# A change to a kernel

A Trainium2 kernel in raw Bass. Each change is traced through the code before it is run; then its result is given, and at the end why.

## The inputs

From the reference program:

~~~python
D_MODEL = 1024
BATCH = 1
SEQ = 256
DEPTH = 1
GRID_W = 64
CTX_LEN = 256
N_HEADS = 6
QK_NOPE_DIM = 128
QK_ROPE_DIM = 64
V_HEAD_DIM = 128
Q_LORA_RANK = 384
KV_LORA_RANK = 256
MLA_WIDTH = N_HEADS * V_HEAD_DIM
FOURIER_GROUPS = 4
FOURIER_GROUP_DIM = 64
FOURIER_WIDTH = FOURIER_GROUPS * FOURIER_GROUP_DIM
MIX_WIDTH = MLA_WIDTH + FOURIER_WIDTH
IN_PROJ_WIDTH = FOURIER_WIDTH + Q_LORA_RANK + KV_LORA_RANK + QK_ROPE_DIM
ROPE_BASE = 10000.0
Q_BLOCK = 128
N_EXPERTS = 32
TOP_K = 4
D_FF = 1024
SWIGLU_LIMIT = 7.0
SWIGLU_ALPHA = 1.702
EXPERT_BLOCK = 128
RMS_EPS = 1e-6
N_MOD = 6
D_A = D_MODEL // 2
GMLP_GROUPS = 4
GMLP_CHUNK = 128
D_B = D_MODEL // 2
CONV_WIDTH = 31
HEAD_DIM = 64
N_HEADS_2 = D_MODEL // 128
D_C = N_HEADS_2 * HEAD_DIM
MOBA_BLOCK = 256
MOBA_TOPK = 3
Q_CHUNK = 128
N_BRANCH = 3
D_BRANCH = 512
W_IN_COLS = 3 * D_A + 3 * D_B + 4 * D_C + N_BRANCH * D_MODEL
ALPHA = (2 * DEPTH) ** 0.25
BETA = (8 * DEPTH) ** -0.25
LN_EPS = 1e-5
DEPTH_3 = 2
N_MOD_3 = 9
def setup_inputs(seed=0):
    out = dict(first_inputs(seed))
    for name, value in second_inputs(seed + 1).items():
        if name != "x":
            out[name + "_2"] = value
    for name, value in third_inputs(seed + 2).items():
        if name != "x":
            out[name + "_3"] = value
    return out
def setup_inputs(seed=0):
    import zlib
    import numpy as np
    out = dict(_drawn_inputs(seed))
    spreads = {}
    factors = {'norm_ffn_post': 2.742,
     'norm_q_lat': 6.343,
     'b_gate': 8.0,
     'b_up': 8.0,
     'b_down': 8.0,
     'mod_b_3': 5.453,
     'norm_g_3': 3.539,
     'pool_scale_3': 6.277,
     'diff_lambda_3': 8.0,
     'diff_subln_g_3': 7.573}
    for name, (base, spread) in spreads.items():
        noise = np.random.default_rng([zlib.crc32(name.encode()), seed]).standard_normal(out[name].shape)
        drawn = base * np.exp(spread * noise) if base else spread * noise
        out[name] = jnp.asarray(drawn.astype(out[name].dtype))
    for name, factor in factors.items():
        out[name] = (out[name] * factor).astype(out[name].dtype)
    return out
~~~

## The kernel

This version passes the check below. Parts that the changes do not touch are left out, as marked.

~~~python
from contextlib import ExitStack, contextmanager
import concourse.bass as bass
import numpy as np
from concourse import mybir
F32 = mybir.dt.float32
F32R = mybir.dt.float32r
I32 = mybir.dt.int32
ALU = mybir.AluOpType
ACT = mybir.ActivationFunctionType
AX = mybir.AxisListType.X
P = 128
D = 1024
SEQ = 256
TT = SEQ // P
KT = D // P
RMS_EPS = 1e-6
LN_EPS = 1e-5
PIECE = 1024
H_MLA, NOPE, ROPE, VDIM = 6, 128, 64, 128
# ... lines 20 to 24 left out
SLOTS = 64
# ... lines 26 to 37 left out
VECTORS = [
    [("norm_attn_pre", 8), ("norm_ffn_pre", 8), ("norm_q_lat", 3), ("norm_kv_lat", 2)],
    [("conv_b_2", 4), ("cv_ln_g_2", 4), ("cv_ln_b_2", 4), ("norm_g_3", 48), ("diff_subln_g_3", 1)],
    [("mod_b_3", 144)], [("conv_w_2", 124)], [("b_gate", 256)], [("b_up", 256)],
]
CONDITIONS = ("c", "c_ctx", "c_3")
class Signal:
    def __init__(self, nc, name, unit=1):
        self.sem, self.unit = nc.alloc_semaphore(name=name), unit
        self.sent, self.seen, self.turn, self.base = 0, {}, 0, 0
    def up(self):
        self.sent += self.unit
        return self.sem, self.unit
    def own(self, back=0):
        return self.sem, self.turn + (self.sent - back * self.unit)
    def next(self, eng, n=1):
        who = eng.engine
        self.seen[who] = self.seen.get(who, self.base) + n * self.unit
        return self.sem, self.turn + self.seen[who]
    def passed(self, eng, n):
        self.next(eng, n)
    def catch_up(self, eng, back=0):
        self.seen[eng.engine] = self.sent - back * self.unit
    def ahead(self, n=1):
        return self.sem, self.base + n * self.unit
# ... lines 63 to 65 left out
        before = [(s.sent, s.seen.get(eng.engine, s.base)) for s, _ in per_turn]
# ... lines 67 to 77 left out
class Core:
    def __init__(self, ctx, nc, ins, out):
        self.nc, self.ins, self.out, self.ctx = nc, ins, out, ctx
        self.bank = [ctx.enter_context(nc.psum_tensor(f"bank{b}", [P, 512], F32)) for b in range(8)]
        self.filled = [Signal(nc, f"filled{b}") for b in range(8)]
        self.emptied = [Signal(nc, f"emptied{b}") for b in range(8)]
        sb = lambda name, shape: ctx.enter_context(nc.sbuf_tensor(name, shape, F32))
        self.stage_signals = []
        self.x = sb("x", [P, TT, D])
        self.hT = sb("hT", [P, KT, SEQ])
        self.ident = sb("ident", [P, P])
        self.ones = sb("ones", [P, P])
        self.vec, n = {}, 0
        for group in VECTORS:
# ... lines 92 to 94 left out
        self.cols = sb("cols", [P, n])
        self.cact = sb("cact", [P, KT])
        self.sq = sb("sq", [P, TT, 2])
        self.spare_column = sb("spare_column", [P, 1])
    def hold(self, name, shape):
        return self.ctx.enter_context(self.nc.sbuf_tensor(name, shape, F32, side="right"))
    def load_root(self, act):
        self.nc.scalar.activation(self.spare_column[:], self.ones[:, 0:1], ACT.Sqrt)
    def warm(self, pe, b, n):
        for _ in range(n):
            self.nc.tensor.matmul(self.bank[b][:, 0:P], self.ones[:], self.ones[:], start=True, stop=True)
# ... lines 106 to 109 left out
    def first_w_in_2(self, sp):
        w_in = self.ins["w_in_2"].rearrange("(k p) n -> p k n", p=P)
# ... lines 112 to 114 left out
    def column(self, name, at=0, n=1):
        a = self.vec[name] + at
        return self.cols[:, a:a + n]
    def claim(self, pe, b):
        if self.filled[b].sent:
            pe.wait_ge(self.emptied[b].sem, self.filled[b].turn + self.filled[b].sent)
    def read(self, eng, b):
        return self.emptied[b].sem, self.filled[b].turn + self.filled[b].seen[eng.engine]
    def copied(self, pe, *banks):
        for b in banks:
            pe.wait_ge(self.emptied[b].sem, self.filled[b].turn + self.filled[b].sent)
class Stage:
    def __init__(self, core, name):
        self.core, self.nc, self.name, self.ctx = core, core.nc, name, ExitStack()
# ... lines 129 to 135 left out
    def sb(self, name, shape, dtype=F32):
        return self.ctx.enter_context(self.nc.sbuf_tensor(f"{self.name}_{name}", shape, dtype))
    def sem(self, name, unit=1):
        signal = Signal(self.nc, f"{self.name}_{name}", unit)
        self.core.stage_signals.append(signal)
        return signal
    def landed(self, name):
# ... lines 143 to 158 stand in the diff
        self.zeroed, self.conditioned = st.sem("pad_zeroed"), st.sem("conditioned")
    def sync_conditions(self, sp):
        for k, name in enumerate(CONDITIONS):
# ... lines 162 to 177 stand in the diff
    def scalar(self, act):
        nc, core = self.nc, self.core
        act.wait_ge(*self.c_in.next(act, len(CONDITIONS)))
        act.wait_ge(*self.zeroed.next(act))
        for k in range(2):
# ... lines 183 to 202 stand in the diff
        for h in range(2):
            o = slice(h * half, (h + 1) * half)
            if first and j == 0 and bias is not None:
                op = vec.scalar_tensor_tensor(dst[:, o], src[:, j, o], c[:, j:j + 1], bias[:, o], ALU.mult, ALU.add)
# ... lines 207 to 215 left out
class SideSums:
    def __init__(self, st, w, first, n_pieces, acc, n_turns, slot=None, bias=None):
        self.st, self.rows, self.acc, self.first = st, KT // 2, acc, first
        self.per_turn = n_pieces // n_turns
        self.n_pieces, self.before, self.n_turns = n_pieces, n_pieces % n_turns, n_turns
# ... lines 221 to 223 left out
        self.w_in = [st.landed(f"side_in{s}") for s in range(2)]
        self.w_used = [st.sem(f"side_used{s}") for s in range(2)]
        self.step = st.sem("side_step")
        self.b_row, self.bias = bias, None
        self.b_in, self.zeroed = st.landed("side_b_in"), st.sem("side_zeroed")
# ... lines 229 to 232 left out
    def gpsimd(self, pool, ready=None):
# ... lines 234 to 268 left out
class Norm:
    def __init__(self, st, x, hT, scale=None, shift=None, tag="", normalise=False, xn=None,
                 squared=False):
        self.st, self.x, self.hT, self.scale, self.shift = st, x, hT, scale, shift
        self.normalise, self.squared = normalise or scale is not None, squared
        self.sum_sq = st.sem(f"sum_sq{tag}")
        self.total, self.root = st.sem(f"total{tag}"), st.sem(f"root{tag}")
        self.normed = st.sem(f"normed{tag}")
        self.inv = st.sem(f"inv{tag}")
        self.hT_dve, self.hT_act = st.sem(f"hT_dve{tag}"), st.sem(f"hT_act{tag}")
        if self.normalise:
            self.xn = st.sb(f"xn{tag}", [P, TT, D]) if xn is None else xn
            self.small = st.sb(f"small{tag}", [P, 4 * TT])
        else:
            self.xn = x
    def scalar(self, act):
        self.scalar_rows(act)
        self.scalar_columns(act)
# ... lines 287 to 297 left out
        nc, core = self.st.nc, self.st.core
# ... lines 299 to 311 left out
    def vector(self, dve):
        self.vector_rows(dve)
        self.vector_columns(dve)
    def vector_rows(self, dve):
        vec = self.st.nc.vector
# ... lines 317 to 332 left out
        nc, core = self.st.nc, self.st.core
# ... lines 334 to 346 left out
    def tensor(self, pe, wait=True):
        nc, core = self.st.nc, self.st.core
# ... lines 349 to 364 left out
class RmsResidual:
    def __init__(self, st, banks, row, y, junk):
        self.st, self.banks, self.row, self.y, self.junk = st, banks, row, y, junk
        self.small = st.sb("post_small", [P, 4, TT])
        self.sq = st.sb("post_sq", [P, TT, 2])
        self.squared, self.total, self.root, self.inv, self.added = [st.sem(f"post_{n}") for n in (
            "squared", "total", "root", "inv", "added")]
# ... lines 372 to 375 left out
    def scalar(self, act):
        core, run = self.st.core, self.st.nc.scalar.activation
        core.load_root(act)
        for t, n, b, o in self.parts():
            act.wait_ge(*core.filled[b].next(act))
            run(self.junk[:, t, o], core.bank[b][:], ACT.Square, accum_out=self.sq[:, t, n:n + 1])\
                .then_inc(*self.squared.up())
            if n:
                act.wait_ge(*self.total.next(act))
                run(self.small[:, 1, t:t + 1], self.small[:, 0, t:t + 1], ACT.Sqrt, scale=1.0 / D)\
                    .then_inc(*self.root.up())
        squares_of_x(core, act, self.added, self.banks)
    def vector(self, dve):
        core, vec, small = self.st.core, self.st.nc.vector, self.small
        for t, n, b, o in self.parts():
# ... lines 391 to 400 left out
            dve.wait_ge(*core.read(dve, b))
            vec.tensor_tensor(core.x[:, t, o], core.x[:, t, o], self.y[:, t, o], ALU.add).then_inc(*self.added.up())
def squares_of_x(core, act, added, banks):
    for t in range(TT):
        for n in range(2):
            act.wait_ge(*added.next(act))
            core.nc.scalar.activation(core.bank[banks[2 * t + n]][:], core.x[:, t, n * 512:(n + 1) * 512], ACT.Square,
                                      accum_out=core.sq[:, t, n:n + 1])
def mla(core):
    nc, ins = core.nc, core.ins
    tab = ins["tables"]
    with Stage(core, "mla") as st:
        win = st.sb("win", [P, KT * D])
        w_in = win[:, 0:KT * W_IN1].rearrange("p (k n) -> p k n", n=W_IN1)
        w_out = win[:, :].rearrange("p (k n) -> p k n", n=D)
        wq = st.sb("wq", [P, QT, H_MLA * (NOPE + ROPE)])
        wkv = st.sb("wkv", [P, KVT, H_MLA * (NOPE + VDIM)])
        wf = st.sb("wf", [P, 2, P])
        tabs = st.sb("tabs", [P, AT["upper"] - AT["cos1"]])
# ... lines 420 to 426 stand in the diff
        brows = st.sb("brows", [P, 512])
        sums = st.sb("sums", [P, 2, 2 * PIECE])
        sums_in = st.landed("sums_in")
        pre = {name: core.column(name, 0, KT) for name in ("norm_attn_pre", "norm_ffn_pre")}
        def load_chunk(sp, c):
            pair, j = c // KT, c % KT
            sp.dma_start(wm[c % RING][:], ins["w_mod"].rearrange("(p j) n -> p j n", j=KT)
                         [:, j, pair * 2 * PIECE:(pair + 1) * 2 * PIECE]).then_inc(*wm_in[c % RING].up())
        def use_chunk(pe, j):
            b = 4
            pe.wait_ge(*wm_in[j % RING].next(pe))
            if j == 0:
                core.claim(pe, b)
            for g in range(4):
                last = nc.tensor.matmul(core.bank[b][32 * g:32 * g + 32, :], core.cpad[:, j, :],
                                        wm[j % RING][:, g * 512:(g + 1) * 512], start=j == 0, stop=j == KT - 1)
            last.then_inc(*(core.filled[b] if j == KT - 1 else wm_used[j % RING]).up())
# ... lines 444 to 452 left out
        def turn_rows(pe, b):
            for j in range(4):
                last = nc.tensor.transpose(core.bank[b][:, j * P:(j + 1) * P], brows[:, j * P:(j + 1) * P],
                                           core.ident[:])
            last.then_inc(*core.filled[b].up())
        def mod_columns(b, piece, which):
# ... lines 459 to 489 stand in the diff
                for pair in range(2):
                    sp.dma_start(sums[0:1, pair, :], ins["b_mod"][4 * pair + 4:4 * pair + 8, :]
                                 .rearrange("(o a) n -> o (a n)", o=1)).then_inc(*sums_in.up())
# ... lines 493 to 518 stand in the diff
            def _(dve):
# ... lines 520 to 561 stand in the diff
            wide = TT * (FOUR + Q_RANK + KV_RANK)
            lat = s1.sb("lat", [P, wide + TT * KV_RANK])
            px = lat[:, 0:wide].rearrange("p (t n) -> p t n", t=TT)
            pc = lat[:, wide:].rearrange("p (t n) -> p t n", t=TT)
# ... lines 566 to 573 left out
            mixT = s1.sb("mixT", [P, KT, SEQ])
            kT = [s1.sb(f"kT{i}", [P, 2 * SEQ]) for i in range(2)]
# ... lines 576 to 580 left out
            apost = ctx_hT[:].rearrange("p k n -> p (k n)")[:, 0:D]
            hidden = core.hT[:].rearrange("p k n -> p (k n)").rearrange("p (t d) -> p t d", t=TT)
            post = RmsResidual(s1, (3, 4, 5, 6), apost, hidden, ctx_x)
            w_out_in, gain_in = s1.landed("w_out_in"), s1.landed("gain_in")
# ... lines 585 to 590 stand in the diff
            SC = float(NOPE + ROPE) ** -0.5
            latents = [px[:, t, FOUR:FOUR + Q_RANK] for t in range(TT)] + \
                      [px[:, t, FOUR + Q_RANK:] for t in range(TT)] + [pc[:, t, :] for t in range(TT)]
            BLOCKS = [(i, t) for t in range(TT) for i in range(2)]
            wq_heads = wq[:].rearrange("p k (h c) -> p k h c", c=NOPE + ROPE)
            wm_used_early = [w.sent - w.seen.get(nc.sync.engine, 0) for w in wm_used]
            at = {}
            def fill(last, b, what):
                last.then_inc(*core.filled[b].up())
                at[what] = b, core.filled[b].sent
            def ready(eng, what):
                b, n = at[what]
                eng.wait_ge(core.filled[b].sem, n)
                return core.bank[b]
            def free(what):
                return core.emptied[at[what][0]].up()
            def taken(eng, *whats):
                for what in whats:
                    b, n = at[what]
                    eng.wait_ge(core.emptied[b].sem, n)
# ... lines 611 to 616 stand in the diff
                    wm_used[s].passed(sp, wm_used_early[s])
# ... lines 618 to 645 stand in the diff
                        last = nc.tensor.matmul(bank[7][:, t * 256:(t + 1) * 256], ctx_hT[:, k, t * P:(t + 1) * P],
                                                w_in[:, k, FOUR + Q_RANK:FOUR + Q_RANK + KV_RANK],
                                                start=k == 0, stop=k == KT - 1)
                fill(last, 7, "pc")
                pe.wait_ge(*small_in.next(pe, 7))
# ... lines 651 to 822 left out
            def _(dve):
# ... lines 824 to 827 left out
                def chunks(count):
                    for _ in range(count):
                        add_chunk(dve, next(todo))
                def take_px(t):
                    src = ready(dve, ("px", t, 0))
                    vec.tensor_copy(px[:, t, 0:448], src[:, 0:448]).then_inc(*free(("px", t, 0)))
                def normalise(first, end, sizes):
                    dve.wait_ge(*lat_sq.next(dve, end - first))
                    for a, b, size in sizes:
                        op = vec.tensor_scalar(stat[:, 6 + a:6 + b], stat[:, a:b], 1.0 / size, RMS_EPS, ALU.mult, ALU.add)
                    op.then_inc(*lat_mean.up())
                    dve.wait_ge(*lat_root.next(dve))
                    vec.reciprocal(stat[:, 18 + first:18 + end], stat[:, 12 + first:12 + end]).then_inc(*lat_inv.up())
                    dve.wait_ge(*lat_inv.own())
# ... lines 842 to 851 stand in the diff
                vec.tensor_copy(pc, src[:].rearrange("p (t n) -> p t n", t=TT)).then_inc(*free("pc"))
                for g in range(2):
                    src = ready(dve, ("dft", g))
                    vec.tensor_copy(fa[:, g, :], src[:]).then_inc(*free(("dft", g)))
                normalise(4, 6, ((4, 6, KV_RANK),))
                dve.wait_ge(*small_in.next(dve, 7))
                taken(dve, "kr")
                src = ready(dve, "kr_turned")
                vec.tensor_tensor(rot[:, 1, :], src[:, 0:SEQ], sin, ALU.mult).then_inc(*free("kr_turned"))
# ... lines 861 to 864 left out
                for b, fs in ((2, (0, 1)), (3, (2,))):
# ... lines 866 to 869 left out
                    op.then_inc(*free(("qlT", b)))
# ... lines 871 to 894 left out
                def finish(p):
                    for i, t in BLOCKS:
                        n = (2 * p + i) * TT + t
                        taken(dve, ("scores", p, i, t))
                        vec.reciprocal(soft[:, 3, n:n + 1], soft[:, 2, n:n + 1]).then_inc(*step.up())
                        dve.wait_ge(*step.own())
                        vec.tensor_scalar(prob[i][:, t, :], prob[i][:, t, :], soft[:, 3, n:n + 1], None, ALU.mult)\
                            .then_inc(*normed.up())
                def take_out(p):
                    src = ready(dve, ("out", p))
                    vec.tensor_copy(mixT[:, 2 * p:2 * p + 2, :], src[:].rearrange("p (i n) -> p i n", i=2))\
                        .then_inc(*free(("out", p)))
                chunks(3)
                take_q(0)
                take_v(0)
                rotate(0)
# ... lines 911 to 919 stand in the diff
                rotate(1)
                take_v(3)
                chunks(2)
# ... lines 923 to 934 left out
                vec.scalar_tensor_tensor(core.mod1[:, 5, :], src[:, KT:2 * KT], 1.0, pre["norm_ffn_pre"],
                                         ALU.add, ALU.mult).then_inc(*free("columns"))
# ... lines 937 to 945 left out
            def _(act):
                run = nc.scalar.activation
                def squares(first, end):
                    for i in range(first, end):
                        junk = kT[i % 2][:, 0:latents[i].shape[-1]]
                        if i >= 2:
                            act.wait_ge(*lat_sq.own(1))
                        run(junk, latents[i], ACT.Square, accum_out=stat[:, i:i + 1]).then_inc(*lat_sq.up())
# ... lines 954 to 962 stand in the diff
                for rows in range(2):
                    for half in range(2):
                        op = run(kr[rows * ROPE:(rows + 1) * ROPE, half * SEQ:(half + 1) * SEQ],
# ... lines 966 to 971 stand in the diff
                gain = core.column("norm_kv_lat", 0, KVT)
                for f in range(KVT):
                    src = ready(act, ("kvT", f))
                    run(kvT[:, f, :], src[:], ACT.Identity, scale=gain[:, f:f + 1]).then_inc(*free(("kvT", f)))
                def keys(h):
                    src = ready(act, ("keys", h))
                    run(kT[h % 2][:], src[:], ACT.Copy).then_inc(*free(("keys", h)))
                def take_v(t):
                    src = ready(act, ("v", t, 0))
                    run(v[:, t, 0:3 * VDIM], src[:, 0:3 * VDIM], ACT.Copy).then_inc(*free(("v", t, 0)))
                def exponents(p):
                    for i, t in BLOCKS:
                        n = (2 * p + i) * TT + t
                        act.wait_ge(*top.next(act))
                        run(prob[i][:, t, :], core.bank[at["scores", p, i, t][0]][:], ACT.Exp, bias=soft[:, 1, n:n + 1],
                            scale=SC, accum_out=soft[:, 2, n:n + 1]).then_inc(*free(("scores", p, i, t)))
# ... lines 988 to 1015 left out
class FirstItem:
    def __init__(self, st):
        self.h_rows = st.sb("h_rows", [P, TT, D])
        self.choice = st.sb("choice", [P, TT, SLOTS])
        self.x_rows, self.xs = st.sb("x_rows", [P, 512]), st.sb("xs", [P, KT * SLOTS])
        self.slot_no = st.sb("slot_no", [P, 2 * SLOTS])
        self.bd = st.sb("bd", [E, D])
        self.post = st.sb("post", [P, D])
        self.bias_in, self.post_in = st.landed("bias_in"), st.landed("post_in")
def adjacent(j):
    first = j // ROWS * ROWS * P + j % ROWS
    return slice(first, first + (P - 1) * ROWS + 1, ROWS)
def route(core, item, gatesT, info, first_slot, expert_of, weights_of, n_items, ends_of, weights):
    nc, ins = core.nc, core.ins
    N = ITEMS + 1
    with Stage(core, "route") as st:
# ... lines 1032 to 1034 left out
        w_in, b_in, small_in = st.landed("w_in"), st.landed("b_in"), st.landed("small_in")
# ... lines 1036 to 1040 left out
        some, need, neg_top, total, inv = [st.sb(n, [P, TT]) for n in ("some", "need", "neg_top", "total", "inv")]
        rounds, ends, past = [st.sb(n, [P, E]) for n in ("rounds", "ends", "past")]
        over_by = st.sb("over_by", [P, E, 4])
        column = st.sb("column", [P, 3])
        diagonal = st.sb("diagonal", [P, 2, N])
        owner = st.sb("owner", [P, N])
        step, topped, exped, gated, masked, chosen, listed = [st.sem(n) for n in (
            "step", "topped", "exped", "gated", "masked", "chosen", "listed")]
# ... lines 1049 to 1224 left out
    def __init__(self, st):
        self.nc, self.ins, self.parts = st.nc, st.core.ins, KT // ROWS
        self.raw = [st.sb(f"raw{i}", [P, ROWS, D]) for i in range(3 * self.parts)]
        self.landed = [st.sem(f"landed{i}").sem for i in range(3 * self.parts)]
    def load(self, sp, which, m, free=None):
        which = which if not isinstance(which, int) else slice(which, which + 1)
# ... lines 1231 to 1237 left out
def experts_tiled(core, item, y, gatesT, info, first_slot, expert_of, weights_of, n_items, ends_of, weights):
    nc, ins = core.nc, core.ins
    PARTS, C, HALF = KT // ROWS, 512, 64
    PIECES = 3 * PARTS
    raw, landed = weights.raw, weights.landed
# ... lines 1243 to 1246 left out
        gate, up, sig, act_s = [st.sb(n, [P, KT * SLOTS]) for n in ("gate", "up", "sig", "act_s")]
# ... lines 1248 to 1254 left out
        sem = lambda n: st.sem(n).sem
# ... lines 1256 to 1263 left out
        own = sem("own")
# ... lines 1265 to 1268 left out
        tiles = lambda a: a[:].rearrange("p (j h s) -> p j h s", h=2, s=SLOTS)
# ... lines 1270 to 1305 left out
            def up(e, expert):
                after(pe, u_taken, e)
                product(expert, 1, U, lambda kt: tiles(xs)[:, kt % 4, kt // 4, :])
# ... lines 1309 to 1475 left out
    nc, ins = core.nc, core.ins
# ... lines 1477 to 1487 left out
        core.ring = core.hold("ring", [P, 2, 4096])
        core.slot_in = [Signal(nc, f"slot_in{s}", 16) for s in range(2)]
        experts_tiled(core, item, y, gatesT, info, first_slot, expert_of, weights_of, n_items, ends_of, weights)
def second(core):
    nc, ins = core.nc, core.ins
    tab = ins["tables"]
    with Stage(core, "second") as st:
        pT = core.big
        A_U, A_V, A_G, B_VAL, B_GLU, B_G, C_Q, C_K, C_V, C_G, MERGE = range(0, 44, 4)
        tiles = lambda a, n=4: pT[:, a:a + n, :]
# ... lines 1498 to 1506 left out
        rows = st.sb("rows", [P, 3, 512])
# ... lines 1508 to 1527 left out
        S = {n: st.sem(n) for n in ("padded", "sig_glu", "conv", "silu_a", "silu_b", "silu_c", "var", "dev",
                                       "av_ready", "step", "z_ready", "neg_top", "exped", "prob_ready",
                                       "centred", "squared", "chan_var", "chan_dev", "scaled", "cv_ready", "yb_ready",
                                       "mixed", "out_var", "out_dev", "added")}
        slopes = [2.0 ** -(8.0 * (h + 1) / H2) for h in range(H2)]
        SC = DH2 ** -0.5
        block = st.block()
        w_in = ins["w_in_2"].rearrange("(k p) n -> p k n", p=P)
# ... lines 1536 to 1915 left out
    def __init__(self, core):
        flat = core.big[:].rearrange("p a b -> p (a b)")
        self.ins = core.ins
        self.wgu = flat[:, 0:8192].rearrange("p (s m k n) -> p s m k n", s=2, m=2, k=KT)
        self.wd = flat[:, 8192:12288].rearrange("p (s f n) -> p s f n", s=2, f=2)
        self.spare = flat[:, 12288:16384]
        self.gu_in = [Signal(core.nc, f"gu_in{s}", 16) for s in range(2)]
        self.wd_in = [Signal(core.nc, f"wd_in{s}", 16) for s in range(2)]
# ... lines 1924 to 1939 left out
class Seven:
    ORDER = ("p1", "p2", "p4", "p5", "p6", "p7", "p3")
    HALF = KT // 2
    def __init__(self, st, hT, turned, sums):
        self.st, self.nc, self.hT, self.t, self.s = st, st.nc, hT, turned, sums
        self.t_ready, self.summed, self.p1_ready = [st.sem(n) for n in ("t_ready", "summed", "p1_ready")]
        self.step = st.sem("seven_step")
    def vector_tokens(self, dve):
        core, half = self.st.core, self.HALF
# ... lines 1949 to 1961 left out
        half, s = self.HALF, self.s
# ... lines 1963 to 1971 left out
        core, half, t, s, hT = self.st.core, self.HALF, self.t, self.s, self.hT
        block = lambda f, r: lambda m, k: w[:, m, half * r + k, f * P:(f + 1) * P]
        total = lambda i: lambda m, k: s[:, i, m, k, :]
# ... lines 1975 to 1979 left out
        tokens, sums = {"p4": 3, "p7": 1}, {"p5": 1, "p6": 2, "p3": 1}
# ... lines 1981 to 1998 left out
    def scalar(self, act, out):
        core = self.st.core
        act.wait_ge(*core.filled[4].next(act))
        self.nc.scalar.activation(out[:, 0, :, 0:P], core.bank[4][:, 0:2 * P].rearrange("p (m n) -> p m n", m=2),
                                  ACT.Copy).then_inc(*self.p1_ready.up())
    def vector(self, dve, out, u):
        core, vec, step = self.st.core, self.nc.vector, self.step
# ... lines 2006 to 2028 left out
def ffn(core, layer, which, scale, shift, gate, beside=None, following=None, early=None, finish=()):
    nc, ins = core.nc, core.ins
# ... lines 2031 to 2044 left out
        wd_used, silu_ready, act_ready, step, added = [st.sem(n) for n in (
            "wd_used", "silu_ready", "act_ready", "step", "added")]
# ... lines 2047 to 2054 left out
        sums = beside and beside[3]
# ... lines 2056 to 2088 left out
            def up(s, first=False):
                pe.wait_ge(*gu_in[s].next(pe, 2))
                seven.tensor(pe, wgu[:, s], first)
# ... lines 2092 to 2229 left out
def residual(core, dve, gate, junk, added, banks=range(4)):
# ... lines 2231 to 2239 left out
    def __init__(self, core, st):
        self.core, self.ins = core, core.ins
        G = len(WINDOWS)
        self.means, self.means_in = st.sb("pool_means", [P, TT, G, SEQ]), st.landed("means_in")
# ... lines 2244 to 2314 left out
def diff_attention(core, wqk, qk_in, scale, shift, gate):
    nc, ins = core.nc, core.ins
    SC = DH3 ** -0.5
# ... lines 2318 to 2816 left out
~~~

## The check

Each version is built for the chip and then run in the instruction-level simulator with its race detector on. The run must end, and the outputs must be finite and agree with the reference within bounds. A version can fail by a data race, a semaphore race, a deadlock, NaN or inf, wrong values, a read of memory that it has not written, or a refusal by the build. The simulator fills memory that was never written with NaN and refuses most reads of bytes that still belong to an earlier tile.

## Change 1, to the kernel above

~~~diff
--- before.py
+++ after.py
@@ -143,16 +143,37 @@
         return self.sem(name, 16)
     def block(self):
         return self.ctx.enter_context(self.nc.Block())
+class RowTiles:
+    def __init__(self, core, st, groups, home):
+        self.core, self.tiles = core, []
+        for group in groups:
+            total, first = sum(r for _, r in group), core.vec[group[0][0]]
+            for a in range(0, total, P):
+                n = len(self.tiles)
+                self.tiles.append((home[:, n, :], st.landed(f"rows{n}"), min(P, total - a), first + a, group, a))
+    def sync(self, sp):
+        for tile, landed, rows, _, group, a in self.tiles:
+            r = 0
+            if len(group) == 1:
+                src = self.core.ins[group[0][0]]
+                sp.dma_start(tile[0:rows, :], src[a:a + rows, :]).then_inc(*landed.up())
+            else:
+                for name, n in group:
+                    sp.dma_start(tile[r:r + n, :], self.core.ins[name]).then_inc(*landed.up())
+                    r += n
+    def tensor(self, pe, b, first, end):
+        at = self.tiles[first][3]
+        for tile, landed, rows, column, group, _ in self.tiles[first:end]:
+            pe.wait_ge(*landed.next(pe, len(group)))
+            last = self.core.nc.tensor.transpose(self.core.bank[b][:, column - at:column - at + rows], tile[0:rows, :],
+                                                 self.core.ident[0:rows, 0:rows])
+        return last
+    def columns(self, first, end):
+        return self.tiles[first][3], self.tiles[end - 1][3] + self.tiles[end - 1][2]
 class Constants:
     def __init__(self, core, st):
         self.core, self.nc, self.ins = core, core.nc, core.ins
-        self.tiles = []
-        for group in VECTORS:
-            total, first = sum(r for _, r in group), core.vec[group[0][0]]
-            for a in range(0, total, P):
-                rows = min(P, total - a)
-                self.tiles.append((st.sb(f"rows{len(self.tiles)}", [P, P]), st.landed(f"rows{len(self.tiles)}"), rows,
-                                   first + a, group, a))
+        self.rows = RowTiles(core, st, VECTORS[:1], st.sb("rows", [P, 1, P]))
         self.ident_in = st.landed("ident_in")
         self.c_in = st.landed("c_in")
         self.craw = st.sb("craw", [P, len(CONDITIONS), KT])
@@ -162,16 +183,6 @@
             sp.dma_start(self.craw[:, k, :], self.ins[name]).then_inc(*self.c_in.up())
         sp.dma_start(self.core.ident[:], self.ins["tables"][:, AT["ident"]:AT["ident"] + P])\
             .then_inc(*self.ident_in.up())
-    def sync_rows(self, sp):
-        for tile, landed, rows, _, group, a in self.tiles:
-            r = 0
-            if len(group) == 1:
-                src = self.ins[group[0][0]]
-                sp.dma_start(tile[0:rows, :], src[a:a + rows, :]).then_inc(*landed.up())
-            else:
-                for name, n in group:
-                    sp.dma_start(tile[r:r + n, :], self.ins[name]).then_inc(*landed.up())
-                    r += n
     def gpsimd(self, pool):
         self.nc.gpsimd.memset(self.core.ones[:], 1.0)
         self.nc.gpsimd.memset(self.core.cpad[:], 0.0).then_inc(*self.zeroed.up())
@@ -183,20 +194,13 @@
             nc.scalar.activation(core.cpad[:, :, k], self.craw[:, k, :], ACT.Silu).then_inc(*self.conditioned.up())
         nc.scalar.activation(core.cact[:], self.craw[:, 2, :], ACT.Silu)
     def tensor(self, pe):
-        nc, core = self.nc, self.core
-        for n, (tile, landed, rows, _, group, _) in enumerate(self.tiles):
-            b = 5 + n % 3
-            pe.wait_ge(*landed.next(pe, len(group)))
-            core.claim(pe, b)
-            nc.tensor.transpose(core.bank[b][:, 0:rows], tile[0:rows, :], core.ident[0:rows, 0:rows])\
-                .then_inc(*core.filled[b].up())
+        self.core.claim(pe, 5)
+        self.rows.tensor(pe, 5, 0, 1).then_inc(*self.core.filled[5].up())
     def vector(self, dve):
-        nc, core = self.nc, self.core
-        for n, (_, _, rows, first, _, _) in enumerate(self.tiles):
-            b = 5 + n % 3
-            dve.wait_ge(*core.filled[b].next(dve))
-            nc.vector.tensor_copy(core.cols[:, first:first + rows], core.bank[b][:, 0:rows])\
-                .then_inc(*core.emptied[b].up())
+        first, end = self.rows.columns(0, 1)
+        dve.wait_ge(*self.core.filled[5].next(dve))
+        self.nc.vector.tensor_copy(self.core.cols[:, first:end], self.core.bank[5][:, 0:end - first])\
+            .then_inc(*self.core.emptied[5].up())
 def add_rows(dve, signal, c, src, dst, first=True, before=(None, None), bias=None):
     vec, half, done = dve, PIECE // 2, list(before)
     for j in range(src.shape[1]):
@@ -420,7 +424,8 @@
         table = lambda name: tabs[:, AT[name] - AT["cos1"]:AT[name] - AT["cos1"] + TABLES[name]]
         ctx_x = st.sb("ctx_x", [P, TT, D])
         ctx_hT = st.sb("ctx_hT", [P, KT, SEQ])
-        small_in, w_in_in = st.landed("small_in"), st.landed("w_in_in")
+        small_in, w_in_in = st.landed("small_in"), [st.landed(f"w_in_in{i}") for i in range(2)]
+        ctx_in = st.landed("ctx_in")
         RING = 3
         wm = [st.sb(f"wm{i}", [P, 2 * PIECE]) for i in range(RING)]
         wm_in, wm_used = [[st.landed(f"wm_in{i}") for i in range(RING)], [st.sem(f"wm_used{i}") for i in range(RING)]]
@@ -459,31 +464,34 @@
             return core.bank[b][:].rearrange("p (j q h r) -> p q r h j", j=4, q=2, h=2)[:, piece, which]
         by_half = lambda a: a.rearrange("p (h j) -> p h j", h=2)
         with Stage(core, "mla_norm") as s0:
-            x_in, ctx_in, brows_in = s0.landed("x_in"), s0.landed("ctx_in"), s0.landed("brows_in")
+            x_in, brows_in = s0.landed("x_in"), s0.landed("brows_in")
             prep = Constants(core, s0)
             nx = Norm(s0, core.x, core.hT, normalise=True)
-            nctx = Norm(s0, ctx_x, ctx_hT, tag="c", normalise=True)
-            zeroed, rows_ready, step, columns = [s0.sem(n) for n in ("zeroed", "rows_ready", "step", "columns")]
+            zeroed, sums_zeroed, columns = [s0.sem(n) for n in ("zeroed", "sums_zeroed", "columns")]
             block = s0.block()
             @block.sync
             def _(sp):
                 prep.sync_conditions(sp)
                 sp.dma_start(core.x[:], ins["x"]).then_inc(*x_in.up())
                 load_chunk(sp, 0)
-                sp.dma_start(ctx_x[:], ins["ctx"]).then_inc(*ctx_in.up())
-                load_chunk(sp, 1)
-                prep.sync_rows(sp)
-                load_chunk(sp, 2)
                 sp.wait_ge(*zeroed.next(sp))
                 for which in range(2):
                     sp.dma_start(brows[which:P:32, :], ins["b_mod"][0:4, :]).then_inc(*brows_in.up())
+                load_chunk(sp, 1)
+                prep.rows.sync(sp)
+                load_chunk(sp, 2)
                 for c in range(RING, KT):
                     sp.wait_ge(*wm_used[c % RING].next(sp))
                     load_chunk(sp, c)
-                sp.dma_start(w_in, ins["w_in"].rearrange("(k p) n -> p k n", p=P)).then_inc(*w_in_in.up())
+                for i in range(2):
+                    sp.dma_start(w_in[:, 4 * i:4 * i + 4, :],
+                                 ins["w_in"].rearrange("(k p) n -> p k n", p=P)[:, 4 * i:4 * i + 4, :])\
+                        .then_inc(*w_in_in[i].up())
+                sp.dma_start(ctx_x[:], ins["ctx"]).then_inc(*ctx_in.up())
                 sp.dma_start(tabs[:], tab[:, AT["cos1"]:AT["upper"]]).then_inc(*small_in.up())
                 sp.dma_start(wq[:], ins["w_q_up"].rearrange("(k p) n -> p k n", p=P)).then_inc(*small_in.up())
                 sp.dma_start(wkv[:], ins["w_kv_up"].rearrange("(k p) n -> p k n", p=P)).then_inc(*small_in.up())
+                sp.wait_ge(*sums_zeroed.next(sp))
                 for g in range(4):
                     o = (g % 2) * 64
                     sp.dma_start(wf[o:o + 64, g // 2, o:o + 64], ins["w_fourier"][g]).then_inc(*small_in.up())
@@ -493,26 +501,21 @@
             @block.gpsimd
             def _(pool):
                 prep.gpsimd(pool)
+                nc.gpsimd.memset(brows[:], 0.0).then_inc(*zeroed.up())
                 nc.gpsimd.memset(wf[:], 0.0)
-                nc.gpsimd.memset(sums[:], 0.0)
-                nc.gpsimd.memset(brows[:], 0.0).then_inc(*zeroed.up())
+                nc.gpsimd.memset(sums[:], 0.0).then_inc(*sums_zeroed.up())
             def modulated(eng, first, run):
-                eng.wait_ge(*columns.next(eng, 3))
-                eng.wait_ge(*core.emptied[5].ahead(len(prep.tiles) // 3 + 1))
-                for hT, m in ((core.hT, 0), (ctx_hT, 2)):
-                    for j in range(first, first + 4):
-                        run(hT[:, j, :], core.mod1[:, m + 1, j:j + 1], core.mod1[:, m, j:j + 1])
+                eng.wait_ge(*columns.next(eng, 2))
+                for j in range(first, first + 4):
+                    run(core.hT[:, j, :], core.mod1[:, 1, j:j + 1], core.mod1[:, 0, j:j + 1])
             @block.scalar
             def _(act):
                 prep.scalar(act)
                 act.wait_ge(*x_in.next(act))
                 nx.scalar(act)
-                act.wait_ge(*ctx_in.next(act))
-                nctx.scalar(act)
-                for n in (nx, nctx):
-                    act.wait_ge(*n.hT_act.own())
+                act.wait_ge(*nx.hT_act.own())
                 for b in (2, 3):
-                    act.wait_ge(*core.emptied[b].ahead(2))
+                    act.wait_ge(*core.emptied[b].ahead(1))
                 modulated(act, 4, lambda a, scale, shift: nc.scalar.activation(a, a, ACT.Identity, scale=scale,
                                                                                 bias=shift))
             @block.vector
@@ -520,42 +523,38 @@
                 dve.wait_ge(*x_in.next(dve))
                 nx.vector(dve)
                 prep.vector(dve)
-                dve.wait_ge(*ctx_in.next(dve))
-                nctx.vector(dve)
                 for b in (0, 1):
-                    dve.wait_ge(*core.emptied[b].ahead(2))
-                for n in (nx, nctx):
-                    dve.wait_ge(*n.hT_dve.own())
+                    dve.wait_ge(*core.emptied[b].ahead(1))
+                dve.wait_ge(*nx.hT_dve.own())
                 dve.wait_ge(*brows_in.next(dve, 2))
-                for b in (5, 6, 7):
-                    dve.wait_ge(*core.read(dve, b))
+                dve.wait_ge(*core.read(dve, 5))
                 dve.wait_ge(*core.filled[4].next(dve))
                 nc.vector.tensor_tensor(brows[:], core.bank[4][:], brows[:], ALU.add)\
                     .then_inc(*core.emptied[4].up())
                 dve.wait_ge(*core.filled[5].next(dve))
-                for which in range(2):
+                def columns_of(which):
                     nc.vector.tensor_copy(by_half(core.mod1[:, 2 * which, :]), mod_columns(5, 0, which))\
                         .then_inc(*columns.up())
-                    op = nc.vector.scalar_tensor_tensor(by_half(core.mod1[:, 2 * which + 1, :]), mod_columns(5, 1, which),
-                                                        1.0, by_half(pre["norm_attn_pre"]), ALU.add, ALU.mult)
-                    op.then_inc(*(core.emptied[5] if which else columns).up())
+                    return nc.vector.scalar_tensor_tensor(by_half(core.mod1[:, 2 * which + 1, :]),
+                                                          mod_columns(5, 1, which), 1.0, by_half(pre["norm_attn_pre"]),
+                                                          ALU.add, ALU.mult)
+                columns_of(0).then_inc(*columns.up())
                 modulated(dve, 0, lambda a, scale, shift: nc.vector.tensor_scalar(a, a, scale, shift, ALU.mult, ALU.add))
+                columns_of(1).then_inc(*core.emptied[5].up())
             @block.tensor
             def _(pe):
                 pe.wait_ge(*prep.ident_in.next(pe))
                 pe.wait_ge(*prep.conditioned.next(pe, 2))
                 use_chunk(pe, 0)
-                nx.tensor(pe)
+                nx.tensor(pe, wait=False)
                 use_chunk(pe, 1)
                 prep.tensor(pe)
-                use_chunk(pe, 2)
-                nctx.tensor(pe)
-                for c in range(3, KT):
+                for c in range(2, KT):
                     use_chunk(pe, c)
+                core.warm(pe, 7, 4)
                 core.copied(pe, 4)
                 core.claim(pe, 5)
                 turn_rows(pe, 5)
-                core.copied(pe, 7)
                 core.warm(pe, 7, 9)
         with Stage(core, "mla_heads") as s1:
             PAIRS = H_MLA // 2
@@ -585,6 +584,10 @@
             kr_done = s1.sem("kr_done")
             lat_sq, lat_mean, lat_root, lat_inv = [s1.sem(f"lat_{n}") for n in ("sq", "mean", "root", "inv")]
             lat_done = s1.sem("lat_done")
+            ctx_sq, ctx_total, ctx_root, ctx_inv, ctx_normed = [s1.sem(f"ctx_{n}") for n in (
+                "sq", "total", "root", "inv", "normed")]
+            ctx_stat = s1.sb("ctx_stat", [P, 10])
+            late_rows = RowTiles(core, s1, VECTORS[1:], mixT[:].rearrange("p k n -> p (k n)").rearrange("p (i n) -> p i n", n=P))
             q_ready = s1.sem("q_ready")
             top, normed = s1.sem("top"), s1.sem("normed")
             step = s1.sem("step")
@@ -611,6 +614,7 @@
             block = s1.block()
             @block.sync
             def _(sp):
+                late_rows.sync(sp)
                 for c in range(KT, KT + RING):
                     load_chunk(sp, c)
                 for s in range(RING):
@@ -618,28 +622,47 @@
                 for c in range(KT + RING, 3 * KT):
                     sp.wait_ge(*wm_used[c % RING].next(sp))
                     load_chunk(sp, c)
-                sp.wait_ge(*core.filled[5].ahead(1))
-                sp.wait_ge(*core.filled[7].ahead(1))
+                sp.wait_ge(*core.filled[5].ahead(2))
+                sp.wait_ge(*core.filled[7].ahead(2))
                 sp.dma_start(apost, ins["norm_attn_post"].partition_broadcast(P)).then_inc(*gain_in.up())
                 sp.dma_start(w_out, ins["w_out"].rearrange("(k p) n -> p k n", p=P)).then_inc(*w_out_in.up())
             @block.tensor
             def _(pe):
                 bank = core.bank
-                pe.wait_ge(*w_in_in.next(pe))
-                for t in range(TT):
-                    for n in range(2):
-                        b = 2 * t + n
-                        core.claim(pe, b)
-                        for k in range(KT):
-                            last = nc.tensor.matmul(bank[b][:, 0:448], core.hT[:, k, t * P:(t + 1) * P],
-                                                    w_in[:, k, n * 448:(n + 1) * 448], start=k == 0, stop=k == KT - 1)
-                        fill(last, b, ("px", t, n))
+                for half in range(2):
+                    pe.wait_ge(*w_in_in[half].next(pe))
+                    for t in range(TT):
+                        for n in range(2):
+                            b = 2 * t + n
+                            if half == 0:
+                                core.claim(pe, b)
+                            for k in range(4 * half, 4 * half + 4):
+                                last = nc.tensor.matmul(bank[b][:, 0:448], core.hT[:, k, t * P:(t + 1) * P],
+                                                        w_in[:, k, n * 448:(n + 1) * 448], start=k == 0, stop=k == KT - 1)
+                            if half:
+                                fill(last, b, ("px", t, n))
+                        if half and t == 0:
+                            for b in range(4, 8):
+                                core.claim(pe, b)
+                            for u in range(TT):
+                                pe.wait_ge(*ctx_normed.next(pe))
+                                for b in range(4, 8):
+                                    for h in range(2):
+                                        j = 2 * (b - 4) + h
+                                        last = nc.tensor.transpose(bank[b][:, h * SEQ + u * P:h * SEQ + (u + 1) * P],
+                                                                   ctx_x[:, u, j * P:(j + 1) * P], core.ident[:])
+                                    if u:
+                                        fill(last, b, ("ctx", b))
+                taken(pe, *[("ctx", b) for b in range(4, 8)])
                 core.claim(pe, 5)
                 for k in range(KT):
                     for s, src in enumerate((core.hT, ctx_hT)):
                         last = nc.tensor.matmul(bank[5][s * ROPE:(s + 1) * ROPE, 0:SEQ], w_in[:, k, W_IN1 - ROPE:W_IN1],
                                                 src[:, k, :], start=k == 0, stop=k == KT - 1)
                 fill(last, 5, "kr")
+                for b, first, end in ((4, 0, 4), (6, 4, 8)):
+                    core.claim(pe, b)
+                    fill(late_rows.tensor(pe, b, first, end), b, ("rows", b))
                 core.claim(pe, 7)
                 for t in range(TT):
                     for k in range(KT):
@@ -842,10 +865,25 @@
                     for i in range(first, end):
                         vec.tensor_scalar(latents[i], latents[i], stat[:, 18 + i:19 + i], None, ALU.mult)\
                             .then_inc(*lat_done.up())
+                dve.wait_ge(*ctx_sq.next(dve, 4))
+                vec.scalar_tensor_tensor(ctx_stat[:, 4:6], ctx_stat[:, 0:2], RMS_EPS * D, ctx_stat[:, 2:4], ALU.add, ALU.add)\
+                    .then_inc(*ctx_total.up())
+                dve.wait_ge(*ctx_root.next(dve))
+                vec.reciprocal(ctx_stat[:, 8:10], ctx_stat[:, 6:8]).then_inc(*ctx_inv.up())
+                dve.wait_ge(*ctx_inv.own())
+                for t in range(TT):
+                    vec.tensor_scalar(ctx_x[:, t, :], ctx_x[:, t, :], ctx_stat[:, 8 + t:9 + t], None, ALU.mult)\
+                        .then_inc(*ctx_normed.up())
                 take_px(0)
+                for b in (5, 7):
+                    src = ready(dve, ("ctx", b))
+                    for h in range(2):
+                        j = 2 * (b - 4) + h
+                        op = vec.tensor_scalar(ctx_hT[:, j, :], src[:, h * SEQ:(h + 1) * SEQ], core.mod1[:, 3, j:j + 1],
+                                               core.mod1[:, 2, j:j + 1], ALU.mult, ALU.add)
+                    op.then_inc(*free(("ctx", b)))
+                take_px(1)
                 chunks(3)
-                take_px(1)
-                chunks(2)
                 normalise(0, 4, ((0, 2, Q_RANK), (2, 4, KV_RANK)))
                 chunks(1)
                 src = ready(dve, "pc")
@@ -911,9 +949,9 @@
                 src = ready(dve, "mixed")
                 vec.tensor_copy(mixT[:, H_MLA:, :], src[:].rearrange("p (g n) -> p g n", g=2)).then_inc(*free("mixed"))
                 take_v(1)
-                chunks(1)
+                chunks(2)
                 maxima(0)
-                chunks(1)
+                chunks(2)
                 finish(0)
                 take_q(1)
                 take_v(2)
@@ -954,9 +992,26 @@
                 def root(first, end):
                     act.wait_ge(*lat_mean.next(act))
                     run(stat[:, 12 + first:12 + end], stat[:, 6 + first:6 + end], ACT.Sqrt).then_inc(*lat_root.up())
+                act.wait_ge(*ctx_in.next(act))
+                for n in range(2):
+                    for t in range(TT):
+                        if n:
+                            act.wait_ge(*ctx_sq.own(1))
+                        run(kT[t][:], ctx_x[:, t, n * 512:(n + 1) * 512], ACT.Square,
+                            accum_out=ctx_stat[:, 2 * n + t:2 * n + t + 1]).then_inc(*ctx_sq.up())
+                act.wait_ge(*ctx_total.next(act))
+                run(ctx_stat[:, 6:8], ctx_stat[:, 4:6], ACT.Sqrt, scale=1.0 / D).then_inc(*ctx_root.up())
                 for t in range(TT):
                     src = ready(act, ("px", t, 1))
                     run(px[:, t, 448:], src[:, 0:448], ACT.Copy).then_inc(*free(("px", t, 1)))
+                    if t == 0:
+                        for b in (4, 6):
+                            src = ready(act, ("ctx", b))
+                            for h in range(2):
+                                j = 2 * (b - 4) + h
+                                op = run(ctx_hT[:, j, :], src[:, h * SEQ:(h + 1) * SEQ], ACT.Identity,
+                                         scale=core.mod1[:, 3, j:j + 1], bias=core.mod1[:, 2, j:j + 1])
+                            op.then_inc(*free(("ctx", b)))
                 taken(act, *[("px", t, n) for t in range(TT) for n in range(2)])
                 squares(0, 4)
                 src = ready(act, "kr")
@@ -966,6 +1021,9 @@
                                  src[half * ROPE:(half + 1) * ROPE, 0:SEQ], ACT.Copy)
                 op.then_inc(*free("kr"))
                 root(0, 4)
+                for b, first, end in ((4, 0, 4), (6, 4, 8)):
+                    src, (at0, at1) = ready(act, ("rows", b)), late_rows.columns(first, end)
+                    run(core.cols[:, at0:at1], src[:, 0:at1 - at0], ACT.Copy).then_inc(*free(("rows", b)))
                 taken(act, "pc")
                 squares(4, 6)
                 root(4, 6)
~~~

### Trace

1. Hunks in order.
- `RowTiles` takes over the row loader. `Constants` keeps only `VECTORS[:1]`, in `rows` [P,1,P] and bank 5.
- The outer stage gets two `w_in_in` signals and `ctx_in`.
- s0 drops `nctx`, reorders its DMAs, adds `sums_zeroed`, lowers the `ahead(2)` waits to `ahead(1)`, calls `nx.tensor(pe, wait=False)`, and moves the context columns after `modulated`.
- s1 adds `ctx_stat`, five ctx signals and `late_rows` in `mixT`. `w_in` is consumed in halves, context transposes use banks 4 to 7, and rows use banks 4 and 6. The sync waits become `ahead(2)`, and four `chunks` calls change.

2. Row tile sizes. Group 0 has 8+8+3+2 = 21 rows, one tile. `VECTORS[1:]` gives 61, then 128+16, 124, 128+128, 128+128: eight tiles. `mixT` is 8*256 = 2048 columns, so 16 tiles of 128. Tiles 0..3 take 61+144+124 = 329 columns of bank 4; tiles 4..7 take 512 columns of bank 6, exactly one bank. `column - at` starts at 0 for each. Tile 0 has five DMAs and PE waits `next(pe, 5)`, value 80, the full total; the others wait 16. Each tile has its own signal, so no partial DMA count can satisfy a wait.

3. Do s0's bank 5 counts still match? `prep.tensor` fills it to 1 and `prep.vector` empties it to 1. `core.read(dve, 5)` asks emptied 1, which orders `cols` before `pre` is read. `claim(pe, 5)` waits for 1, `turn_rows` makes filled 2, and `columns_of(1)` makes emptied 2. The loose `ahead(len//3+1)` wait is gone. ACT now needs `mod1` 0 and 1 only, and `columns` reaches 2 after exactly those two writes on DVE. The third increment follows on the same engine and belongs to `mod1[:, 2]`, which ACT does not read in s0.

4. s0 banks 0 to 3. Only `nx` fills them, so one empty each matches `ahead(1)`. DVE handles hT 0..3 and ACT handles 4..7, each with its own `hT_*.own()`. The waits on the other normaliser left together with it.

5. `nx.tensor(pe, wait=False)`: what does `wait` switch off? The body (lines 349 to 364) is left out. If it is a final wait for the copies, s1's `core.claim(pe, b)` for banks 0 to 3 supplies it. If it guarded `xn`, the transpose would race. The printed lines do not decide this; it stays open as a risk.

6. s0 memsets and DMAs. Pool clears brows with `zeroed`, then wf, then sums with `sums_zeroed`. SP waits for `zeroed` before the `b_mod` rows, and for `sums_zeroed` before the wf and sums DMAs. Each core works through its queue in order, and completion needs all eight, so the sums increment covers wf too. `small_in` still totals 7. SP's first ring wait is for c=3, after PE's chunk 0, and chunk 0 needs nothing behind that wait. `warm(pe, 7, ...)` now writes a bank that nobody has read in s0, so the removed `copied(pe, 7)` guarded nothing remaining. `ones` is ready through Pool, ACT and `conditioned`.

7. Is the context `mod1` ready in s1? `columns_of(1)` ends s0's DVE body, and s1's ACT reads `mod1[:, 2:4]` after its `ctx_total` wait, whose increment sits on a later DVE instruction and so covers it. PE, however, reads `core.hT` in s1 after ACT's in-place modulation with only the `w_in_in` wait, while bank emptying came before that modulation. So the design places an ordering at the end of a block. That code is not printed, so this rests on structure. The same boundary covers reuse of s0 bytes by `lat`; all s0-local DMAs (x, rows, brows, conditions, ident) are waited for inside s0.

8. Context statistics. ACT waits for `ctx_in`, then writes columns 0, 1, 2, 3 as `2*n+t`. At n=1, t=0 two are sent and `own(1)` is 1, protecting kT[0]; at t=1 it is 2, protecting kT[1]. DVE waits for 4 and forms s0 + eps*D + s1 over `[:, 0:2]` and `[:, 2:4]`. Sqrt scales by 1/D and the reciprocal lands in 8:10 after the root. `ctx_inv.own()` stands before the pointer scalars are used, as the Trainium skill requires for a same-engine read after write (VectorE, the DRAIN section). ACT's later junk writes to kT follow `ctx_total`, which follows all four squares.

9. PE in s1, traced.
- Half 0: banks 0..3 claimed, k 0..3, start at k=0.
- Half 1, t=0: k 4..7, fills of banks 0 and 1.
- Claims 4 to 7, waits `ctx_normed` 1, transposes u=0 into [0:128] and [256:384]. Then 2, u=1 into [128:256] and [384:512], and fill.
- t=1: banks 2 and 3 finish.

The open groups in 2 and 3 are in other banks, so the transposes cannot clear their bits. Bank b holds j = 2(b-4)+h, the index both readers use. DVE frees 5 and 7, ACT 4 and 6. `taken(pe, ...)` stands before kr and pc read `ctx_hT`.

10. Could this deadlock? DVE: ctx normalisation, px(0,0), ctx 5 and 7, px(1,0), chunks. ACT: squares, root, px(0,1), ctx 4 and 6, px(1,1). PE issues px(0,*), needs `ctx_normed`, which depends on ACT and DVE work placed before any px wait, then ctx, then px(1,*). No backward edge. Next, PE fills kr, rows 4, rows 6, pc. ACT takes kr, waits for `lat_mean`, then copies rows. DVE reaches `normalise(0, 4)` after three chunks supplied by SP, without needing pc. It closes.

11. SP's overwrite of w_in and ctx_hT. In s1 bank 5 is now filled by ctx then kr, and bank 7 by ctx then pc, so `ahead(2)` names kr and pc, the last readers of both. With `ahead(1)` counting from the stage base in the passing code, the base moves with the stage. Earlier px matmuls precede on PE, which completes in order.

12. `mixT` reuse. The row tiles occupy `mixT[:, 0:4]`. `mixed` writes from slot 6, and `take_out(0)` and `take_out(1)` overwrite 0..3 only after PE results issued later than the row transposes. `core.cols` past 21 is now written late; the columns visible in mla (norm_attn_pre, norm_ffn_pre, norm_kv_lat) lie in group 0, as does norm_q_lat. Other names belong to later parts. Readers between lines 651 and 822 are not shown.

13. Chunks. Old 3+2 became 3, and old 1 and 1 became 2 and 2: the total is kept. Before `take_q(0)` the printed count falls from 9 to 7, and it is equal again at `finish(0)`. A PE wait on pair 0's sums in that interval would hang, but the visible column use comes late. Only unseen lines could overturn that.

14. Operands and space. Transposes are fp32, and ScalarE and VectorE read PSUM with fp32 pointer scalars, which is legal. ACT and DVE take different banks. s1 grows by 40 bytes of `ctx_stat`; the total cannot be formed. Roughly fifteen new signals replace a similar number removed.

15. Weighing. No printed line yields a fault. The riskiest new access is the `ctx_hT` read by kr, closed by `taken(pe, *[("ctx", b) ...])`. The remaining doubt is the unseen meaning of `wait=False`, whose bad reading would be a race, and hidden chunk consumers. The forecast is that the version passes.

Verdict before the run: it passes the check (chance of passing: 82 in 100).

### Result

The version passed the check. It also gave the right result on a Trainium2 chip.

## Why change 1 passed

A near version failed with a data race:

~~~text
RaceCondition: Single-core race (core 0)
WRITE(mla_wf) without proper synchronization with prior op WRITE(mla_wf) which is Pool instruction #8, but this WRITE is only synchronized with Pool instructions through #7. The current op is SDMA packets on HWDGE queue of SP (qSPDynamicHW) engines 0,1,2,3,4,5,6,7,8,9,10,11,12,13,14,15 (#25 on engine 0).
Prior Instruction I-95 :  PL Memset out=[dt.float32@mla_wf_set:[[256, 128], [1, 256]]] mode=Const constant=0 
[cut]
~~~

From that version to this one:

~~~diff
--- before.py
+++ after.py
@@ -492,8 +492,8 @@
                 sp.dma_start(wq[:], ins["w_q_up"].rearrange("(k p) n -> p k n", p=P)).then_inc(*small_in.up())
                 sp.dma_start(wkv[:], ins["w_kv_up"].rearrange("(k p) n -> p k n", p=P)).then_inc(*small_in.up())
+                sp.wait_ge(*sums_zeroed.next(sp))
                 for g in range(4):
                     o = (g % 2) * 64
                     sp.dma_start(wf[o:o + 64, g // 2, o:o + 64], ins["w_fourier"][g]).then_inc(*small_in.up())
-                sp.wait_ge(*sums_zeroed.next(sp))
                 for pair in range(2):
                     sp.dma_start(sums[0:1, pair, :], ins["b_mod"][4 * pair + 4:4 * pair + 8, :]
~~~

The easiest place to break was the reordering of the Pool memsets. The old order was `wf`, `sums`, `brows`, with `zeroed` on the last, so SP's `zeroed` wait covered all three. Now `brows` comes first and carries `zeroed`; `wf` and `sums` follow, and only `sums` carries `sums_zeroed`. SP's `zeroed` wait therefore no longer covers `wf`.

The line that keeps this right is `sp.wait_ge(*sums_zeroed.next(sp))`, placed ahead of the four `w_fourier` DMAs. The `wf` memset has no increment of its own. Each Pool core reaches the `sums` memset only after its share of `wf`, and the increment comes after all eight finish, so that wait orders both memsets before the DMAs.

The near version had the wait below the `wf` loop. Its message fits: the SP DMA write to `mla_wf` was ordered after Pool instructions only through #7, while the `mla_wf` memset is #8. Likely #7 is the `brows` memset. A late memset could erase landed weights.

The deciding rule: an SP DMA over bytes that a Pool memset clears needs a wait met only after that memset completes. The message shows it, and the GPSIMD page supports completion by all cores.

Two other new accesses close in print: `taken(pe, *[("ctx", b) ...])` precedes the reads of `ctx_hT`, and `ahead(2)` names the `kr` and `pc` fills.

The trace in hindsight. The forecast was right. Step 6 decided it: it says SP waits "for `sums_zeroed` before the wf and sums DMAs" and that the increment "covers wf too", which is what the near version lacked. Step 1 is false at "four `chunks` calls change": three do, one `chunks(2)` removed and two `chunks(1)` raised to `chunks(2)`; the first `chunks(3)` keeps its count. Step 13's 9, 7 and equal totals recount correctly. Step 5 rested on the left-out body behind `wait=False`, step 7 on the unprinted block boundary, and steps 12 and 13 on left-out readers. The pass settles those doubts for this version in the simulator; the chip run gave the right result but does not prove each order.

To carry over. When memsets on one queue are reordered or their increment is moved, list each buffer they clear and check that every DMA into it comes after a wait met by that memset or a later one on the same queue.
